# A change to a kernel

A Trainium2 kernel in raw Bass. Each change is traced through the code before it is run; then its result is given, and at the end why.

## The inputs

From the reference program:

~~~python
D_MODEL = 1024
BATCH = 1
SEQ = 512
DEPTH = 1
GRID_W = 64
CTX_LEN = 256
D_MIX = D_MODEL
C_CONV = D_MIX // 2
CONV_K = 31
N_HEADS = 8
QK_NOPE = 64
QK_ROPE = 32
V_DIM = 64
Q_LORA = 384
KV_LORA = 256
D_FF = 2816
FFN_K = 3
Q_BLOCK = 128
ROPE_THETA = 10000.0
LN_EPS = 1e-5
ALPHA = (2 * DEPTH) ** 0.25
BETA = (8 * DEPTH) ** -0.25
D_IN = 2 * C_CONV + Q_LORA + KV_LORA + QK_ROPE
SOFTMAX_SCALE = (QK_NOPE + QK_ROPE) ** -0.5
F32 = jnp.float32
RMS_EPS = 1e-6
N_ATTN_HEADS = 8
ATTN_HEAD_DIM = 64
ATTN_W = N_ATTN_HEADS * ATTN_HEAD_DIM
IDX_HEADS = 16
IDX_DIM = 32
IDX_Q = IDX_HEADS * IDX_DIM
TOPK_MAX = 256
Q_BLOCK_2 = 64
N_BUCKETS = 32
MAX_DISTANCE = 128
RWKV_HEADS = 8
RWKV_HEAD = 64
RWKV_W = RWKV_HEADS * RWKV_HEAD
DECAY_LORA = 64
ICLR_LORA = 64
GATE_LORA = 128
RWKV_IN = 3 * RWKV_W + DECAY_LORA + ICLR_LORA + GATE_LORA
GN_EPS = 64e-5
RWKV_START = 3 * ATTN_W + IDX_Q + IDX_DIM + IDX_HEADS
N_IN = RWKV_START + RWKV_IN + 2 * D_MODEL
N_EXPERTS = 64
N_GROUPS = 8
def setup_inputs(seed=0):
    out = dict(first_inputs(seed))
    for name, value in second_inputs(seed + 1).items():
        if name != "x":
            out[name + "_2"] = value
    return out
def setup_inputs(seed=0):
    import zlib
    import numpy as np
    out = dict(_drawn_inputs(seed))
    spreads = {}
    factors = {'conv_dw_b': 3.715,
     'conv_ln_b': 4.115,
     'q_norm_g': 5.28,
     'kv_norm_g': 3.186,
     'norm1_g_2': 3.768,
     'k_k_2': 64.0,
     'k_a_2': 5.123,
     'lnx_g_2': 36.528,
     'lnx_b_2': 44.16,
     'final_g_2': 7.494,
     'conv_ln_g': 2.814,
     'rel_bias_2': 5.876,
     'decay_up_2': 4.434,
     'norm2_g_2': 8.0,
     'router_bias_2': 7.524}
    for name, (base, spread) in spreads.items():
        noise = np.random.default_rng([zlib.crc32(name.encode()), seed]).standard_normal(out[name].shape)
        drawn = base * np.exp(spread * noise) if base else spread * noise
        out[name] = jnp.asarray(drawn.astype(out[name].dtype))
    for name, factor in factors.items():
        out[name] = (out[name] * factor).astype(out[name].dtype)
    return out
~~~

## The kernel

This version passes the check below. Parts that the changes do not touch are left out, as marked.

~~~python
from contextlib import ExitStack
from types import SimpleNamespace
import numpy as np
import concourse.bass as bass
from concourse import mybir
F32 = mybir.dt.float32
I32 = mybir.dt.int32
U32 = mybir.dt.uint32
ALU = mybir.AluOpType
ACT = mybir.ActivationFunctionType
AX = mybir.AxisListType
P = 128
# ... lines 13 to 58 left out
class Memory:
# ... lines 60 to 76 left out
    def release(self, *names):
        for name in names:
            at, n, _ = self.place[name]
            self.free.append((at, n))
        merged = []
        for at, n in sorted(x for x in self.free if x[1]):
            if merged and merged[-1][0] + merged[-1][1] == at:
                merged[-1] = (merged[-1][0], merged[-1][1] + n)
            else:
                merged.append((at, n))
        self.free = merged
def setup(nc, ctx, dram):
    K = SimpleNamespace(dram=dram)
    arena = ctx.enter_context(nc.sbuf_tensor("arena", [P, ARENA], F32))
    K.memory = Memory(arena, ARENA)
    K.dma_signal = lambda name: Signal(nc, ctx, name)
    sb = K.buffer = K.memory.buffer
    K.signal = lambda name: Signal(nc, ctx, name)
    K.ident = sb("ident", [P, P])
    K.ones = sb("ones", [P, P])
    K.cols = sb("cols", [P, NCOLS])
    K.ws = sb("ws", [P, 2, WS_COLS])
    K.mod = sb("mod", [P, MOD, 2])
    K.fold = sb("fold", [P, 8, KD])
    K.res = sb("res", [P, NT, D])
    K.row = sb("row", [P, 4, D])
    K.stats = sb("stats", [P, 6, 2, 6])
    K.mv = sb("mv", [P, 6, 2])
    K.rstd = sb("rstd", [P, 6])
    K.psum = ctx.enter_context(nc.psum_tensor("psum", [P, 8 * 512], F32))
    K.bank = [K.psum[:, 512 * i:512 * i + 512] for i in range(8)]
    K.ws_landed = [K.signal(f"ws_landed{i}") for i in range(2)]
    K.ws_issued = 0
    K.ws_freed = []
    K.ws_taken = 0
    K.act_step = K.signal("act_step")
    K.dve_step = K.signal("dve_step")
    K.pool_step = K.signal("pool_step")
    K.rows_landed = K.signal("rows_landed")
# ... lines 116 to 129 left out
    K.own = []
    K.ws_freed = [None] * len(K.ws_freed)
# ... lines 132 to 134 left out
    K.signal = signal
def col(K, name, i=0, n=1):
# ... lines 137 to 164 left out
def free(K, signal, value=None):
# ... lines 166 to 172 left out
def phase_modulate(nc, K, ctx):
    d, sb = K.dram, K.buffer
    K.h1 = K.buffer("h1", [P, KD, KEYS])
# ... lines 176 to 192 left out
    with nc.Block() as block:
# ... lines 194 to 236 left out
        def _(act):
# ... lines 238 to 242 left out
            root.by(act.activation(K.rstd[:, :], K.rstd[:, :], ACT.Sqrt))
# ... lines 244 to 256 left out
        def _(dve):
# ... lines 258 to 261 left out
            link(dve, dve.tensor_scalar(K.rstd[:, :], K.mv[:, :, 1], LN_EPS, None, ALU.add), var)
            dve.wait_ge(root.sem, 1)
            link(dve, dve.reciprocal(K.rstd[:, :], K.rstd[:, :]), K.dve_step)
            for j, x in enumerate(tiles):
                normed.by(dve.tensor_scalar(x, x, K.mv[:, j, 0:1], K.rstd[:, j:j + 1], ALU.subtract, ALU.mult))
# ... lines 267 to 276 left out
    K.memory.release("ada_w_stage", "cx", "gt")
def phase_project(nc, K, ctx):
    d = K.dram
    sb = K.buffer
    K.vpad = sb("vpad", [P, 4, T + 2 * PAD])
    K.cq = sb("cq", [P, KQ, T])
    K.ckv = sb("ckv", [P, KKV, KEYS])
    K.kr = sb("kr", [P, KEYS])
    K.rope = sb("rope", [P, 2, T])
# ... lines 286 to 288 left out
    K.arow = sb("arow", [P, 4, D])
# ... lines 290 to 397 left out
    K.memory.release("h1", "sg", "krs", "ada2_stage", "ada2_part", "silu_c")
def phase_mix(nc, K, ctx):
    d = K.dram
    sb = K.buffer
    K.cat = sb("cat", [P, KD, T])
# ... lines 403 to 437 left out
    with nc.Block() as block:
# ... lines 439 to 559 left out
        def _(pool):
            pool.wait_ge(K.gates_out.sem, 16)
            spread(K, pool, 0, d.gate_rows[0, 0:KD, :].rearrange("k p -> (k p)"))
            spread(K, pool, 1, d.rows[ROWS.index("b_o")])
# ... lines 564 to 626 left out
    K.memory.release("sq", "rs", "qn", "qr", "qs", "kn", "v", "prob", "probT", "nmax", "rsum", "att", "vpad", "cq", "ckv", "kr", "rope")
def project_tokens(K, pe, lhs, tiles, per, mm, before=None):
# ... lines 629 to 645 left out
def phase_output(nc, K, ctx):
    d, sb, sig = K.dram, K.buffer, K.signal
    K.h = sb("h", [P, KD, T])
# ... lines 649 to 651 left out
    with nc.Block() as block:
# ... lines 653 to 661 left out
        def _(dve):
            for t in range(NT):
# ... lines 664 to 667 left out
                link(dve, dve.tensor_scalar(K.rstd[:, t:t + 1], K.mv[:, t, 1:2], LN_EPS, None, ALU.add), var)
                dve.wait_ge(root.sem, t + 1)
                link(dve, dve.reciprocal(K.rstd[:, t:t + 1], K.rstd[:, t:t + 1]), K.dve_step)
                normed.by(dve.tensor_scalar(K.res[:, t, :], K.res[:, t, :], K.mv[:, t, 0:1], K.rstd[:, t:t + 1], ALU.subtract, ALU.mult))
        @block.scalar
        def _(act):
            for t in range(NT):
                act.wait_ge(var.sem, t + 1)
                root.by(act.activation(K.rstd[:, t:t + 1], K.rstd[:, t:t + 1], ACT.Sqrt))
# ... lines 677 to 679 left out
    K.memory.release("gated", "cat")
def phase_ffn_up(nc, K, ctx):
    d, sb, sig = K.dram, K.buffer, K.signal
    K.hmid = sb("hmid", [P, NF, T])
# ... lines 684 to 688 left out
    with nc.Block() as block:
# ... lines 690 to 747 left out
        def _(pool):
            pool.wait_ge(K.gates_out.sem, 16)
            spread(K, pool, 0, d.gate_rows[0, KD:2 * KD, :].rearrange("k p -> (k p)"))
            for slot, name in ((1, "b_down"), (2, "ln1_g"), (3, "ln1_b")):
                spread(K, pool, slot, d.rows[ROWS.index(name)])
# ... lines 753 to 761 left out
    K.memory.release("ffn_taps", "ffn_conv")
def phase_ffn_down(nc, K, ctx):
    d, sb, sig = K.dram, K.buffer, K.signal
# ... lines 765 to 771 left out
    with nc.Block() as block:
# ... lines 773 to 796 left out
        def _(pool):
            spread(K, pool, 1, d.rows[ROWS.index("ln2_g")])
            spread(K, pool, 2, d.rows[ROWS.index("ln2_b")])
        @block.vector
        def _(dve):
            for t in range(NT):
# ... lines 803 to 807 left out
                link(dve, dve.tensor_scalar(K.rstd[:, t:t + 1], K.mv[:, t, 1:2], LN_EPS, None, ALU.add), var)
                dve.wait_ge(root.sem, t + 1)
                link(dve, dve.reciprocal(K.rstd[:, t:t + 1], K.rstd[:, t:t + 1]), K.dve_step)
                link(dve, dve.tensor_scalar(x, x, K.mv[:, t, 0:1], K.rstd[:, t:t + 1], ALU.subtract, ALU.mult), K.dve_step)
# ... lines 812 to 814 left out
            for t in range(NT):
                dve.wait_ge(squared.sem, t + 1)
                link(dve, dve.tensor_scalar(K.rstd[:, t:t + 1], K.rstd[:, t:t + 1], 1.0 / D, RMS_EPS, ALU.mult, ALU.add), ms)
                dve.wait_ge(root2.sem, t + 1)
                link(dve, dve.reciprocal(K.rstd[:, t:t + 1], K.rstd[:, t:t + 1]), K.dve_step)
                scaled.by(dve.tensor_scalar(z[:, t, :], K.res[:, t, :], K.rstd[:, t:t + 1], None, ALU.mult))
        @block.scalar
        def _(act):
            for t in range(NT):
                act.wait_ge(var.sem, t + 1)
                root.by(act.activation(K.rstd[:, t:t + 1], K.rstd[:, t:t + 1], ACT.Sqrt))
            for t in range(NT):
                act.wait_ge(normed.sem, t + 1)
                squared.by(act.activation(z[:, t, :], K.res[:, t, :], ACT.Square, accum_out=K.rstd[:, t:t + 1]))
            for t in range(NT):
                act.wait_ge(ms.sem, t + 1)
                root2.by(act.activation(K.rstd[:, t:t + 1], K.rstd[:, t:t + 1], ACT.Sqrt))
# ... lines 832 to 834 left out
    K.rows_expected = K.rows_landed.n
    K.memory.release("gated2", "z", "hmid")
# ... lines 837 to 839 left out
def phase_in2(nc, K, ctx):
    d, sb, sig = K.dram, K.buffer, K.signal
    K.z = sb("z2", [P, NZ, T])
    K.v2 = sb("v2", [P, NT, T])
    K.toe = sb("toe", [P, HEADS, T])
# ... lines 845 to 848 left out
    K.toe_dma = toe_dma
# ... lines 850 to 940 left out
    K.memory.release("relb", "hot", "toe_line")
# ... lines 942 to 944 left out
def phase_sparse(nc, K, ctx):
    d, sb, sig = K.dram, K.buffer, K.signal
    K.att2 = sb("att2", [P, 4, T])
# ... lines 948 to 1105 left out
    K.memory.release("iw", "dots", "masked1", "masked2", "masked3", "top", "logit", "nmax2", "rsum2", "v2", "toe")
# ... lines 1107 to 1111 left out
def phase_recur(nc, K, ctx):
    d, sb, sig = K.dram, K.buffer, K.signal
# ... lines 1114 to 1223 left out
    K.memory.release("small_r")
# ... lines 1225 to 1401 left out
    K.memory.release("masks", "ar", "bk", "pc")
def phase_branches(nc, K, ctx):
    d, sb, sig = K.dram, K.buffer, K.signal
# ... lines 1405 to 1407 left out
    K.h2 = sb("h2", [P, NT, D])
    mean, rstd = sb("gn_mean", [P, 32]), sb("gn_rstd", [P, 32])
# ... lines 1410 to 1423 left out
    with nc.Block() as block:
# ... lines 1425 to 1464 left out
        def _(act):
            for n, (kind, m) in enumerate(units):
                if kind == "at" and m == 0:
                    act.wait_ge(gvar.sem, 1)
                    groot.by(act.activation(rstd[:, :], rstd[:, :], ACT.Sqrt))
# ... lines 1470 to 1476 left out
            for t in range(NT):
                act.wait_ge(x2.sem, t + 1)
                squared.by(act.activation(K.h2[:, t, :], K.res[:, t, :], ACT.Square, accum_out=K.rstd[:, t:t + 1]))
                act.wait_ge(ms.sem, t + 1)
                root.by(act.activation(K.rstd[:, t:t + 1], K.rstd[:, t:t + 1], ACT.Sqrt))
# ... lines 1482 to 1485 left out
        def _(dve):
# ... lines 1487 to 1491 left out
            link(dve, dve.tensor_reduce(rstd[:, :], groups(sq[:, :, :]), AX.X, ALU.add), K.dve_step)
            link(dve, dve.tensor_scalar(rstd[:, :], rstd[:, :], 1.0 / 64, GN_EPS, ALU.mult, ALU.add), gvar)
            dve.wait_ge(groot.sem, 1)
            link(dve, dve.reciprocal(rstd[:, :], rstd[:, :]), K.dve_step)
            gnormed.by(dve.tensor_tensor(yg, yg, spread_group(rstd[:, :]), ALU.mult))
# ... lines 1497 to 1508 left out
            for t in range(NT):
# ... lines 1510 to 1514 left out
                link(dve, dve.tensor_scalar(K.rstd[:, t:t + 1], K.rstd[:, t:t + 1], 1.0 / D, RMS_EPS, ALU.mult, ALU.add), ms)
                dve.wait_ge(root.sem, t + 1)
                link(dve, dve.reciprocal(K.rstd[:, t:t + 1], K.rstd[:, t:t + 1]), K.dve_step)
                link(dve, dve.scalar_tensor_tensor(out=K.h2[:, t, :], in0=x, scalar=K.rstd[:, t:t + 1], in1=K.arow[:, 2, :], op0=ALU.mult, op1=ALU.mult), K.dve_step)
                scaled.by(dve.tensor_tensor(K.h2[:, t, :], K.h2[:, t, :], K.arow[:, 1, :], ALU.add))
    K.memory.release("sq_gn", "gated3", "h2", "gn_mean", "gn_rstd", "z2", "att2")
# ... lines 1521 to 1524 left out
UNROLL = 3
BIG = 1.0e30
RC_LOWER, RC_TOKEN, RC_BLOCK, RC_STEPS, RC_N = 0, 64, 68, 69, 101
def phase_route(nc, K, ctx):
    d, sb, sig = K.dram, K.buffer, K.signal
    w_r, bias, const, tri = sb("router_w", [P, KD, EXPERTS]), sb("router_bias", [P, EXPERTS]), sb("route_const", [P, RC_N]), sb("tri", [P, P])
    K.shared = sb("shared", [P, NT, D])
    K.weight, slot_f = sb("weight", [P, NT, TOP]), sb("slot_f", [P, NT, TOP])
    K.slot = sb("slot", [P, NT * TOP]).bitcast(U32)
    K.table = sb("block_table", [1, BLOCKS + 8]).bitcast(I32)
    K.tok = sb("block_tokens", [P, BLOCKS + 8]).bitcast(U32)
# ... lines 1536 to 1553 left out
    K.steps_at = steps_at
# ... lines 1555 to 1627 left out
            step = lambda ins: link(dve, ins, r_step)
            tt, ts = dve.tensor_tensor, dve.tensor_scalar
            link(dve, dve.memset(ones[:, :], 1.0), r_step)
            dve.wait_ge(small.sem, 64)
            dve.wait_ge(expo.sem, 1)
            step(ts(sc[:, :, :], sc[:, :, :], 1.0, None, ALU.add))
            step(dve.reciprocal(sc[:, :, :], sc[:, :, :]))
            step(tt(ch[:, :, :], sc[:, :, :], bias[:, :].unsqueeze(1).to_broadcast([P, NT, EXPERTS]), ALU.add))
            for n in range(NT * GROUPS):
                last = dve.max(top2[:, n, :], grp(ch[:, :, :])[:, n, :])
                r_step.by(last)
            dve.wait_ge(r_step.sem, r_step.n)
            step(tt(gs[:, :, :].rearrange("p t g -> p (t g)"), top2[:, :, 0], top2[:, :, 1], ALU.add))
            for t in range(NT):
                mine = gs[:, t, :].unsqueeze(2).to_broadcast([P, GROUPS, GROUPS])
                other = gs[:, t, :].unsqueeze(1).to_broadcast([P, GROUPS, GROUPS])
                c1, c2 = (x[:, t, :].rearrange("p (g o) -> p g o", o=GROUPS) for x in (cmp_, cmp2))
                step(tt(c1, other, mine, ALU.is_gt))
                step(tt(c2, other, mine, ALU.is_equal))
            lower = const[:, RC_LOWER:RC_LOWER + 64].unsqueeze(1).to_broadcast([P, NT, 64])
            step(tt(cmp2[:, :, :], cmp2[:, :, :], lower, ALU.mult))
            step(tt(cmp_[:, :, :], cmp_[:, :, :], cmp2[:, :, :], ALU.add))
            g1 = gsel[:, :, :].rearrange("p t g -> p (t g)")
            step(dve.tensor_reduce(g1, cmp_[:, :, :].rearrange("p t (g o) -> p (t g) o", o=GROUPS), AX.X, ALU.add))
            step(ts(g1, g1, TOP_GROUPS - 0.5, None, ALU.is_lt))
            spread_g = lambda ap: ap.unsqueeze(2).to_broadcast([P, NT * GROUPS, EXPERTS // GROUPS])
            step(tt(grp(ch[:, :, :]), grp(ch[:, :, :]), spread_g(g1), ALU.mult))
            step(ts(g1, g1, -1.0, BIG, ALU.add, ALU.mult))
            step(tt(grp(ch[:, :, :]), grp(ch[:, :, :]), spread_g(g1), ALU.add))
            for t in range(NT):
                step(dve.max(top[:, t, :], ch[:, t, :]))
                step(dve.match_replace(tmp[:, t, :], top[:, t, :], ch[:, t, :], TAKEN))
            link(dve, tt(sel[:, :, :], tmp[:, :, :], ch[:, :, :], ALU.not_equal), selected)
            step(tt(sc[:, :, :], sc[:, :, :], sel[:, :, :], ALU.mult))
            step(dve.tensor_reduce(tot[:, :], sc[:, :, :], AX.X, ALU.add))
            step(dve.reciprocal(tot[:, :], tot[:, :]))
            step(ts(tot[:, :], tot[:, :], 2.5, None, ALU.mult))
            step(tt(sc[:, :, :], sc[:, :, :], tot[:, :].unsqueeze(2).to_broadcast([P, NT, EXPERTS]), ALU.mult))
            dve.wait_ge(cnt_mm.sem, 1)
            cnt = K.bank[2][:, 0:EXPERTS]
            step(ts(blk[:, :], cnt, 0.5, None, ALU.is_gt))
            for k in range(1, T // BLOCK):
                step(dve.scalar_tensor_tensor(out=blk[:, :], in0=cnt, scalar=BLOCK * k + 0.5, in1=blk[:, :], op0=ALU.is_gt, op1=ALU.add))
            step(dve.tensor_tensor_scan(bend[:, :], ones[:, :], blk[:, :], 0.0, ALU.mult, ALU.add))
            step(ts(eb[:, :], ones[:, 0:8], 0.0, None, ALU.mult))
            step(ts(eq[:, 0, :], bend[:, :], const[:, RC_BLOCK:RC_BLOCK + 1], None, ALU.is_le))
            step(dve.tensor_reduce(eb[:, 0:1], eq[:, 0, :], AX.X, ALU.add))
            link(dve, ts(eb[:, 0:1], eb[:, 0:1], EXPERTS - 1.0, None, ALU.min), eb_done)
            step(ts(trips[:, :], const[:, RC_STEPS:RC_STEPS + 32], bend[:, EXPERTS - 1:EXPERTS], None, ALU.is_lt))
            step(dve.tensor_reduce(tot[:, 0:1], trips[:, :], AX.X, ALU.add))
            step(ts(tot[:, 0:1], tot[:, 0:1], -1.0, None, ALU.add))
            step(tt(blk[:, :], bend[:, :], blk[:, :], ALU.subtract))
            step(ts(blk[:, :], blk[:, :], float(BLOCK), 1.0, ALU.mult, ALU.add))
            step(tt(tmp[:, :, :], K.bank[1][:, 0:NT * EXPERTS].rearrange("p (t e) -> p t e", e=EXPERTS), blk[:, :].unsqueeze(1).to_broadcast([P, NT, EXPERTS]), ALU.add))
            step(tt(tmp[:, :, :], tmp[:, :, :], sel[:, :, :], ALU.mult))
            for t in range(NT):
                step(dve.max(slot_f[:, t, :], tmp[:, t, :]))
            link(dve, ts(K.slot[:, :], slot_f[:, :, :].rearrange("p t j -> p (t j)"), -1.0, None, ALU.add), slots_done)
            for t in range(NT):
                a = tmp[:, t, :].unsqueeze(1).to_broadcast([P, TOP, EXPERTS])
                b = slot_f[:, t, :].unsqueeze(2).to_broadcast([P, TOP, EXPERTS])
                step(tt(eq[:, :, :], a, b, ALU.is_equal))
                step(tt(eq[:, :, :], eq[:, :, :], sc[:, t, :].unsqueeze(1).to_broadcast([P, TOP, EXPERTS]), ALU.mult))
                step(dve.tensor_reduce(K.weight[:, t, :], eq[:, :, :], AX.X, ALU.add))
            for m in range(2):
                dve.wait_ge(sg_act.sem, m + 1)
                dve.wait_ge(gu_mm.sem, m + 3)
                sh_mul.by(tt(act_h[:, m, :], hg[:, m, :], K.bank[6 + m], ALU.mult))
            dve.wait_ge(eb_t.sem, 1)
            step(dve.tensor_copy(K.table[:, 0:BLOCKS], K.bank[3][0:1, 0:BLOCKS]))
            step(dve.tensor_copy(K.table[:, steps_at:steps_at + 1], tot[0:1, 0:1]))
            dve.wait_ge(list_t.sem, 1)
            step(dve.tensor_copy(K.tok[:, 0:BLOCKS + 1], K.bank[4][:, 0:BLOCKS + 1]))
    K.memory.release("router_w", "router_bias", "route_const", "tri", "slot_f", "r_score", "r_choice", "r_tmp", "r_sel", "r_top2", "r_gs", "r_gsel",
                     "r_cmp", "r_cmp2", "r_top", "r_tot", "r_eq", "r_blk", "r_bend", "r_ones", "r_eb", "r_trips", "r_zero", "r_lists", "shared_h",
                     "shared_g", "h", "row", "ws")
def phase_experts(nc, K, ctx):
    d, sb, sig = K.dram, K.buffer, K.signal
    U = UNROLL
    gu, down = sb("e_gu", [P, U, KD * 2 * E_FF]), sb("e_down", [P, U, 2 * D])
# ... lines 1708 to 1713 stand in the diff
    turned, xt_act, xt_dve = sig("e_x_turned"), sig("e_xt_by_act"), sig("e_xt_by_dve")
    gu_mm, silu, product = sig("e_gu_summed"), sig("e_silu"), sig("e_product")
    h_turned, ht_out = sig("e_h_turned"), sig("e_ht_written")
    down_mm, out_act, out_dve = sig("e_down_summed"), sig("e_out_by_act"), sig("e_out_by_dve")
    table = K.table
    def steps(engine, step, last=None):
        more = engine.value_load(table[0:1, K.steps_at:K.steps_at + 1], min_val=1, max_val=BLOCKS // U - 1)
        for s in range(U):
            step(0, s)
        with engine.Fori(1, more + 1) as i:
            for s in range(U):
                step(i, s)
        if last:
            last(more)
    def blocks_done(engine, signal, i, s, off):
        first = s + off + 1
        if isinstance(i, int):
            if U * i + first > 0:
                engine.wait_ge(signal.sem, U * i + first)
        else:
            engine.wait_ge(signal.sem, i * U + first)
    def landed(engine, signals, i, s, off):
        at = s + off
        if isinstance(i, int):
            if i + at // U + 1 > 0:
                engine.wait_ge(signals[at % U].sem, 16 * (i + at // U + 1))
        else:
            engine.wait_ge(signals[at % U].sem, i * 16 + 16 * (at // U + 1))
    def at(i, n):
        return bass.ds(i * U + n, 1) if not isinstance(i, int) else slice(U * i + n, U * i + n + 1)
    with nc.Block() as block:
        @block.tensor
        def _(pe):
            def turn_x(i, s, off):
                b = (s + off) % U
                landed(pe, x_in, i, s, off)
                blocks_done(pe, xt_act, i, s, off - 1)
                blocks_done(pe, xt_dve, i, s, off - 1)
                for k in range(KD):
                    last = pe.transpose(K.psum[:, P * k:P * k + P], xg[:, b, P * k:P * k + P], K.ident[:, :])
                last.then_inc(turned.sem, 1)
            def down_products(i, s):
                b = (s - 1) % U
                blocks_done(pe, ht_out, i, s, -1)
                landed(pe, down_in, i, s, -1)
                blocks_done(pe, out_act, i, s, -2)
                blocks_done(pe, out_dve, i, s, -2)
                for half in range(2):
                    for k in range(2):
                        last = pe.matmul(K.bank[5 + half], ht[:, b, P * k:P * k + P], down[:, b, D * k + 512 * half:D * k + 512 * half + 512],
                                         start=(k == 0), stop=(k == 1))
                last.then_inc(down_mm.sem, 1)
            def step(i, s):
                turn_x(i, s, 1)
                landed(pe, gu_in, i, s, 0)
                for k in range(KD):
                    last = pe.matmul(K.bank[2 + s], xt[:, s, P * k:P * k + P], gu[:, s, 2 * E_FF * k:2 * E_FF * (k + 1)], start=(k == 0), stop=(k == KD - 1))
                last.then_inc(gu_mm.sem, 1)
                if not (isinstance(i, int) and s == 0):
                    down_products(i, s)
                blocks_done(pe, product, i, s, 0)
                for k in range(2):
                    last = pe.transpose(K.bank[7][:, P * k:P * k + P], h[:, s, P * k:P * k + P], K.ident[:, :])
                last.then_inc(h_turned.sem, 1)
            turn_x(0, 0, 0)
            steps(pe, step, lambda n: down_products(n, U))
        @block.scalar
        def _(act):
            def move_x(i, s, off):
                blocks_done(act, turned, i, s, off)
                blocks_done(act, gu_mm, i, s, off - U)
                act.activation(xt[:, (s + off) % U, 0:512], K.bank[0], ACT.Copy).then_inc(xt_act.sem, 1)
            def move_out(i, s):
                blocks_done(act, down_mm, i, s, -1)
                landed(act, out_dma, i, s, -1 - U)
                act.activation(out[:, (s - 1) % U, 0:512], K.bank[5], ACT.Copy).then_inc(out_act.sem, 1)
            def step(i, s):
                move_x(i, s, 1)
                blocks_done(act, gu_mm, i, s, 0)
                blocks_done(act, product, i, s, -U)
                act.activation(g[:, s, :], K.bank[2 + s][:, 0:E_FF], ACT.Silu).then_inc(silu.sem, 1)
                if not (isinstance(i, int) and s == 0):
                    move_out(i, s)
                blocks_done(act, h_turned, i, s, 0)
                act.activation(ht[:, s, :], K.bank[7][:, 0:E_FF], ACT.Copy).then_inc(ht_out.sem, 1)
            def rest(n):
                move_out(n, U)
                for s in range(U):
                    act.wait_ge(out_dma[s].sem, n * 16 + 16)
                    act.activation(g[:, 0, s:s + 1], K.rstd[:, 0:1], ACT.Copy)
            move_x(0, 0, 0)
            steps(act, step, rest)
        @block.vector
        def _(dve):
            def move_x(i, s, off):
                blocks_done(dve, turned, i, s, off)
                blocks_done(dve, gu_mm, i, s, off - U)
                dve.tensor_copy(xt[:, (s + off) % U, 512:D], K.bank[1]).then_inc(xt_dve.sem, 1)
            def move_out(i, s):
                blocks_done(dve, down_mm, i, s, -1)
                landed(dve, out_dma, i, s, -1 - U)
                dve.tensor_copy(out[:, (s - 1) % U, 512:D], K.bank[6]).then_inc(out_dve.sem, 1)
            def step(i, s):
                move_x(i, s, 1)
                blocks_done(dve, silu, i, s, 0)
                blocks_done(dve, h_turned, i, s, -U)
                dve.tensor_tensor(h[:, s, :], g[:, s, :], K.bank[2 + s][:, E_FF:2 * E_FF], ALU.mult).then_inc(product.sem, 1)
                if not (isinstance(i, int) and s == 0):
                    move_out(i, s)
            move_x(0, 0, 0)
            steps(dve, step, lambda n: move_out(n, U))
        @block.gpsimd
        def _(pool):
            def gather(i, s, off):
                blocks_done(pool, turned, i, s, off - U)
# ... lines 1829 to 1835 stand in the diff
        @block.sync
        def _(sp):
            def store(i, s, off):
                blocks_done(sp, out_act, i, s, off)
                blocks_done(sp, out_dve, i, s, off)
                b = (s + off) % U
                dst = d.expert_out[at(i, s + off)].rearrange("a p n -> (a p) n")
                sp.dma_start(dst, out[:, b, :]).then_inc(out_dma[b].sem, 16)
            def step(i, s):
                e = sp.value_load(table[0:1, at(i, s)], min_val=0, max_val=EXPERTS - 1)
                blocks_done(sp, down_mm, i, s, -U)
                sp.dma_start(gu[:, s, :], d.exp_gu[bass.ds(e, 1)].rearrange("a p n -> (a p) n")).then_inc(gu_in[s].sem, 16)
                sp.dma_start(down[:, s, :], d.exp_down[bass.ds(e, 1)].rearrange("a p n -> (a p) n")).then_inc(down_in[s].sem, 16)
                if not isinstance(i, int):
                    store(i, s, -U)
            def rest(n):
# ... lines 1852 to 1858 stand in the diff
    yg, out, gated = sb("c_rows", [P, RING, D]), sb("c_out", [P, NT, D]), sb("c_gated", [P, D])
    frow = sb("final_row", [P, D])
    sem_in = [K.dma_signal(f"c_landed{n}") for n in range(RING)]
    row_in, used, x3, squared, ms, root, done, stored = (sig(n) for n in ("final_landed", "c_used", "x3", "x3_squared", "x3_ms", "x3_root", "out_ready", "out_stored"))
    with nc.Block() as block:
        @block.gpsimd
        def _(pool):
            for n in range(NT * TOP):
                if n >= RING:
                    pool.wait_ge(used.sem, n - RING + 1)
                sem_in[n % RING].by(pool.indirect_dma_start(yg[:, n % RING, :], None, d.expert_out.rearrange("b p n -> (b p) n"),
                                                            bass.IndirectOffsetOnAxis(ap=K.slot[:, n:n + 1], axis=0)), 16)
        @block.vector
        def _(dve):
            for t in range(NT):
                x, s = K.res[:, t, :], K.shared[:, t, :]
                for j in range(TOP):
                    n = TOP * t + j
                    dve.wait_ge(sem_in[n % RING].sem, 16 * (n // RING + 1))
                    link(dve, dve.scalar_tensor_tensor(out=s, in0=yg[:, n % RING, :], scalar=K.weight[:, t, j:j + 1], in1=s, op0=ALU.mult, op1=ALU.add), used)
                link(dve, dve.tensor_tensor(gated[:, :], s, K.arow[:, 3, :], ALU.mult), K.dve_step)
                link(dve, dve.tensor_tensor(x, x, gated[:, :], ALU.add), x3)
                dve.wait_ge(squared.sem, t + 1)
                link(dve, dve.tensor_scalar(K.rstd[:, t:t + 1], K.rstd[:, t:t + 1], 1.0 / D, RMS_EPS, ALU.mult, ALU.add), ms)
                dve.wait_ge(root.sem, t + 1)
                link(dve, dve.reciprocal(K.rstd[:, t:t + 1], K.rstd[:, t:t + 1]), K.dve_step)
                dve.wait_ge(row_in.sem, 16)
                done.by(dve.scalar_tensor_tensor(out=out[:, t, :], in0=x, scalar=K.rstd[:, t:t + 1], in1=frow[:, :], op0=ALU.mult, op1=ALU.mult))
        @block.scalar
        def _(act):
            for t in range(NT):
                act.wait_ge(x3.sem, t + 1)
                squared.by(act.activation(out[:, t, :], K.res[:, t, :], ACT.Square, accum_out=K.rstd[:, t:t + 1]))
                act.wait_ge(ms.sem, t + 1)
                root.by(act.activation(K.rstd[:, t:t + 1], K.rstd[:, t:t + 1], ACT.Sqrt))
        @block.sync
        def _(sp):
            row_in.by(sp.dma_start(frow[:, :], d.rows[ROWS.index("final_g_2")].partition_broadcast(P)), 16)
            for t in range(NT):
                sp.wait_ge(done.sem, t + 1)
                stored.by(sp.dma_start(d.out[P * t:P * t + P, :], out[:, t, :]), 16)
            sp.wait_ge(stored.sem, stored.n)
PHASES = [phase_modulate, phase_project, phase_mix, phase_output, phase_ffn_up, phase_ffn_down, phase_in2, phase_sparse, phase_recur, phase_branches, phase_route, phase_experts, phase_combine]
def build(nc, d, upto=99):
    d.w_in = [d.w_in0[0], d.w_in0[1], d.w_in_q, d.w_in_kv]
    with ExitStack() as ctx, ExitStack() as owner:
        K = setup(nc, ctx, d)
        K.own = []
        for n, phase in enumerate(PHASES[:upto]):
            if n in (0, 5, 9):
                new_signals(nc, K, owner, ctx)
            phase(nc, K, ctx)
        if upto < 99:
            with nc.Block() as block:
                @block.sync
                def _(sp):
                    for x in K.ws_landed:
                        sp.wait_ge(x.sem, x.n)
    return K
SCRATCH = {"gate_rows": (2, 2 * KD, P), "toe_line": (HEADS, TOE), "toe_wide": (P * HEADS * TOE + P,), "h2": (T, D), "slot_tokens": ((BLOCKS + 1) * BLOCK, 1), "expert_out": (BLOCKS, BLOCK, D)}
def _columns(v):
    return np.ascontiguousarray(np.reshape(v, (-1, P)).T)
def _tiles(w, size):
    inner, outer = w.shape
    w = w.reshape(inner // P, P, outer // size, size)
    return np.ascontiguousarray(w.transpose(2, 1, 0, 3)).reshape(outer // size, P, -1)
def _rows(w, size):
    inner, outer = w.shape
    w = w.reshape(inner // P // size, size, P, outer)
    return np.ascontiguousarray(w.transpose(0, 2, 1, 3)).reshape(inner // P // size, P, -1)
def _swapped(n):
    return np.concatenate([np.arange(n // 2, n), np.arange(n // 2)])
def _rope_tables():
    rows = np.arange(T) // 64
    cols_ = np.arange(T) % 64
    n_freq = QK_ROPE // 4
    inv = np.float32(10000.0) ** (-np.arange(n_freq, dtype=np.float32) / np.float32(n_freq))
    ang = np.concatenate([rows[:, None].astype(np.float32) * inv, cols_[:, None].astype(np.float32) * inv], axis=-1)
    cos, sin = np.cos(ang).T, np.sin(ang).T
    c, s = np.concatenate([cos, cos]), np.concatenate([-sin, sin])
# ... lines 1939 to 1947 left out
def lay_out(**inputs):
# ... lines 1949 to 1960 left out
    o["rows"] = np.stack([a[n].reshape(-1) for n in ROWS])
# ... lines 1962 to 2031 left out
~~~

## The check

Each version is built for the chip and then run in the instruction-level simulator with its race detector on. The run must end, and the outputs must be finite and agree with the reference within bounds. A version can fail by a data race, a semaphore race, a deadlock, NaN or inf, wrong values, a read of memory that it has not written, or a refusal by the build. The simulator fills memory that was never written with NaN and refuses most reads of bytes that still belong to an earlier tile.

## Change 1, to the kernel above

~~~diff
--- before.py
+++ after.py
@@ -1708,6 +1708,7 @@
     xg, xt = sb("e_x", [P, U, D]), sb("e_xt", [P, U, D])
     g, h, ht, out = sb("e_g", [P, U, E_FF]), sb("e_h", [P, U, E_FF]), sb("e_ht", [P, U, E_FF]), sb("e_out", [P, U, D])
     rows = sb("e_rows", [P, 8]).bitcast(U32)
+    wait_for = sb("e_wait_for", [P, 8])
     row_step = sig("e_rows_ready")
     gu_in, down_in, out_dma = ([sig(f"{n}{s}") for s in range(U)] for n in ("e_gu_landed", "e_down_landed", "e_out_stored"))
     x_in = [K.dma_signal(f"e_x_landed{s}") for s in range(U)]
@@ -1829,7 +1830,7 @@
                 b = (s + off) % U
                 pool.tensor_copy(rows[:, b:b + 1], K.tok[:, at(i, s + off)]).then_inc(row_step.sem, 1)
                 blocks_done(pool, row_step, i, s, off)
-                pool.tensor_copy(rows[:, U + b:U + b + 1], rows[:, b:b + 1])
+                pool.tensor_tensor(wait_for[:, b:b + 1], K.rstd[:, 0:1], K.rstd[:, 0:1], ALU.max)
                 pool.indirect_dma_start(xg[:, b, :], None, d.h2, bass.IndirectOffsetOnAxis(ap=rows[:, b:b + 1], axis=0)).then_inc(x_in[b].sem, 16)
             gather(0, 0, 0)
             steps(pool, lambda i, s: gather(i, s, 1))
@@ -1852,7 +1853,7 @@
                 for s in range(U):
                     store(n, s, 0)
             steps(sp, step, rest)
-    K.memory.release("e_gu", "e_down", "e_x", "e_xt", "e_g", "e_h", "e_ht", "e_out", "e_rows")
+    K.memory.release("e_gu", "e_down", "e_x", "e_xt", "e_g", "e_h", "e_ht", "e_out", "e_rows", "e_wait_for")
 def phase_combine(nc, K, ctx):
     d, sb, sig = K.dram, K.buffer, K.signal
     RING = 8
~~~

### Trace

1. Hunk one allocates `wait_for = sb("e_wait_for", [P, 8])`, 8 columns of the arena, after `rows`. Hunk two, in Pool's `gather`, replaces `tensor_copy(rows[:, U + b:U + b + 1], rows[:, b:b + 1])` by `tensor_tensor(wait_for[:, b:b + 1], K.rstd[:, 0:1], K.rstd[:, 0:1], ALU.max)`. Hunk three adds `"e_wait_for"` to the release list. No semaphore, PSUM bank or DMA is altered.

2. Space. With F32, as `K.rstd` and the other `sb` buffers appear to be, `[P, 8]` costs 32 bytes per partition. The sum of live buffers cannot be formed, because `ARENA` and the body of `Memory` are left out; growth is tiny. Release appends the range and merges neighbours, so `e_rows` and `e_wait_for` join again before `phase_combine` allocates. Columns used are b = 0, 1, 2 of 8, so nothing goes out of bounds.

3. Is the removed write to `rows[:, 3:6]` needed by someone? The gather's offset is `ap=rows[:, b:b + 1]` with b = (s + off) % 3, hence columns 0 to 2. No printed line reads columns 3 to 5. No consumer loses its data.

4. Does the gather DMA still see its indices? `gather(0, 0, 0)`: b = 0, the copy into `rows[:, 0:1]` increments `row_step` to 1, and `blocks_done(pool, row_step, 0, 0, 0)` waits for 0 + 0 + 0 + 1 = 1. Then come the max and the DMA. Trip i = 0, s = 2, off 1: b = 0, block 3, the copy is the fourth increment and the wait is 4. Inside the loop at i = 1, s = 0: block 4, fifth increment, wait 1·3 + 2 = 5. With a last loop index n, s = 2 copies block 3n + 3, its count is 3n + 4, and the wait is 3n + 2 + 1 + 1 = 3n + 4. The wait sits before both the removed and the new instruction, so the index write is complete before the DMA is issued. The dummy's data never carried that order.

5. Can the next copy into `rows[:, b]`, or the next gather into `xg[:, b]`, overtake the earlier DMA? For block 3 the first line waits `turned` ≥ 0 + 2 + (1 - 3) + 1 = 1. PE raises `turned` for block 0 only after `landed(pe, x_in, ...)` at 16, that is after gather 0 has finished both reading its offsets and writing `xg`. These lines stand unchanged.

6. Who writes `K.rstd[:, 0:1]`? In `phase_branches`, t = 0, DVE's `tensor_scalar`, ACT's Sqrt and the final `reciprocal` write column 0 over all partitions, earlier than the route and experts phases. `K.rstd` is not in any printed release list. It is therefore written, and should be finite as it scaled `h2`.

7. Does anyone write `K.rstd` while Pool reads it? In the experts block the one other user is ACT's `rest`, `act.activation(g[:, 0, s:s + 1], K.rstd[:, 0:1], ACT.Copy)`, which reads. The next writer is ACT's `accum_out=K.rstd[:, t:t + 1]` in `phase_combine`, in another `nc.Block()`. Between the branches' last `reciprocal` and Pool's first read lie the ends of the branches and route blocks, and DVE waits on its own `dve_step` after that reciprocal through `link` (its body is left out). The printed ACT read at the end of this phase depends on the same separation; Pool's read starts earlier in the block but still behind its start.

8. Do two writes of `wait_for[:, b]` collide? Block 0 and block 3 both write column 0. Between them Pool waits on `row_step` for blocks 1, 2 and 3, each raised by a Pool copy issued after the block-0 max. By the Trainium skill's GPSIMD reference, each core serves the same 16 partitions of every instruction and takes them in turn, so the same column is never written by different cores. Nobody reads `wait_for`, so no stale byte or NaN can travel.

9. Is the instruction legal on Pool? Both inputs are SBUF F32 `[128, 1]`, the output is SBUF F32 `[128, 1]`, and PSUM is not touched. The skill names `TENSOR_TENSOR` and elementwise max among GPSIMD's work. Two SBUF inputs can contend with DVE for the shared port, which costs time only. The start partitions are all 0.

10. Weighing. The riskiest new access is Pool's read of `K.rstd[:, 0:1]`; it closes on the DVE `reciprocal` in `phase_branches` two blocks earlier and on the absence of any writer in this block. The index ordering rests on `blocks_done(pool, row_step, i, s, off)`, which remains. The forecast is that the version passes, with a small reserve for the unseen allocator and block boundaries.

Verdict before the run: it passes the check (chance of passing: 91 in 100).

### Result

The version was refused by the build.

~~~text
AssertionError: tensor_tensor on nc.gpsimd: max with in0 dt.float32, in1 dt.float32 and out dt.float32 has no Pool-engine datapath: with a floating-point out the Pool engine runs only pow, or add, subtract and mult on floating-point inputs (neuron-cc: NCC_IBIR766 "the Pool engine only supports pow/add/subtract/mult for float TensorTensor", or NCC_IXCG966 / NCC_IXCG083 when in0 is a 32- or 64-bit integer); use nc.vector.tensor_tensor
  line 1911, in build: phase(nc, K, ctx)
  line 1826, in phase_experts: @block.gpsimd
  line 1835, in _: gather(0, 0, 0)
  line 1833, in gather: pool.tensor_tensor(wait_for[:, b:b + 1], K.rstd[:, 0:1], K.rstd[:, 0:1], ALU.max)
~~~

## Trying a fix

The build refuses `pool.tensor_tensor(wait_for[:, b:b + 1], K.rstd[:, 0:1], K.rstd[:, 0:1], ALU.max)`, reached from `gather(0, 0, 0)`: both inputs and the output are float32, and for a floating-point output Pool has only pow, or add, subtract and mult on floating-point inputs. The second hunk set this off by choosing `ALU.max`; the earlier `tensor_copy` used no such operation. Step 9 judged the instruction legal from its memories, shapes and start partitions, but the operation is restricted too. A repair must name a supported operation while keeping Pool's read of `K.rstd` and its write to `wait_for`. No printed line reads `wait_for`, so the value is free; `ALU.add` suffices. The message's `nc.vector` would move the instruction away from Pool's order. No other printed Pool line uses `tensor_tensor`.

~~~diff
--- before.py
+++ after.py
@@ -1831,5 +1831,5 @@
                 pool.tensor_copy(rows[:, b:b + 1], K.tok[:, at(i, s + off)]).then_inc(row_step.sem, 1)
                 blocks_done(pool, row_step, i, s, off)
-                pool.tensor_tensor(wait_for[:, b:b + 1], K.rstd[:, 0:1], K.rstd[:, 0:1], ALU.max)
+                pool.tensor_tensor(wait_for[:, b:b + 1], K.rstd[:, 0:1], K.rstd[:, 0:1], ALU.add)
                 pool.indirect_dma_start(xg[:, b, :], None, d.h2, bass.IndirectOffsetOnAxis(ap=rows[:, b:b + 1], axis=0)).then_inc(x_in[b].sem, 16)
             gather(0, 0, 0)
~~~

Float32 add is in the message's own list, so the refusal should go. The doubled value stays finite and is read by nobody; counts and space are unchanged. What the refusal may have hidden is a race on `K.rstd[:, 0:1]` or on the repeated writes of `wait_for[:, b:b + 1]`. The former is likely closed by the block boundaries, and the removed copy also rewrote its column on Pool without a semaphore of its own. A pass is expected. Chance of passing: 91 in 100.

The patched version passed the check.

The run confirms that `ALU.add` builds, and that the first and third hunks and the `K.rstd` read pass beside it; the patched version was not run on a chip. The patch cures the fault for the check and gives up only the maximum as the unread value. That the block boundaries close the read of `K.rstd[:, 0:1]` was only called likely: the body of `link` and parts of `phase_branches` and `phase_route` are left out, so the printed code does not show every access before Pool's read.

## Why change 1 failed

The deciding rule comes from the message: Pool's float `tensor_tensor` has a closed set of operations, and maximum is outside it. No wait, slot or value enters into it. The skill's GPSIMD page advises VectorE for "Elementwise add/mul/max on a tile"; the message is what names the operations that the build accepts. Before the change the line was safe because a `tensor_copy` carries no ALU operation to refuse.

On a chip. The build refuses this version, so no program exists and nothing reaches a chip.

The trace in hindsight. Step 9 went wrong. It wrote that the skill "names `TENSOR_TENSOR` and elementwise max among GPSIMD's work". The page's row with max lists VectorE under "Use" and GPSIMD under "Don't use"; its worked GPSIMD `TENSOR_TENSOR` is an add. Operand memory, dtype and shape were checked, but the pair of engine and ALU op was taken as legal. The printed code gave a warning: every other printed `tensor_tensor` is on the vector engine, and Pool's compute in `gather` was only `tensor_copy`, so `ALU.max` on Pool was a combination that no other printed line uses. The forecast in step 10 carried this error on.

Step 8 gives the page's account rightly: core k serves the same 16 partitions of every instruction, one instruction after another. Its words "the same column is never written by different cores" are wrong as they stand, since all eight cores write each 128-partition column; what holds is that no byte is written by two cores. Its conclusion stands: the waits on `row_step` that it names, each raised by a Pool copy issued after the block-0 max, order the two writes, and every Pool operand in `gather` starts at partition 0.

The wait counts in step 4 recount correctly: 1, 4, 5 and 3n + 4. Step 7 names no second fault; the patched version keeps the same read of `K.rstd` and passes.

To carry over. When a change puts a `tensor_tensor` with a floating-point output on `nc.gpsimd`, check the ALU op itself against the engine's permitted set (by the message pow, or add, subtract and mult on floating-point inputs), besides memory, dtype and shape.
